# Earlier first scores and key factors in the attention section, and opening row transposes interleaved with the first column projection

A Trainium2 kernel in raw Bass, reviewed for correctness before it was run.

## The reference

~~~python
import jax
import jax.numpy as jnp
from jax import lax
import numpy as np
D_MODEL = 1024
BATCH = 1
SEQ = 256
DEPTH = 2
DEC_BATCH = 8
DEC_SEQ = 4
PAST_LEN = 2048
PAGE_SIZE = 128
POOL_WINDOWS = (2, 4, 8, 16)
N_POOL_GROUPS = len(POOL_WINDOWS)
POOL_GROUP = D_MODEL // 8
POOL_W = N_POOL_GROUPS * POOL_GROUP
POOL_STATE = max(POOL_WINDOWS) - 1
ATT_GROUPS = ((128, 1), (512, 4), (2048, 16))
N_ATT_GROUPS = len(ATT_GROUPS)
HEAD_DIM = 64
HEADS_PER_GROUP = D_MODEL // 128
N_ATT_HEADS = N_ATT_GROUPS * HEADS_PER_GROUP
GROUP_W = HEADS_PER_GROUP * HEAD_DIM
QKV_W = N_ATT_GROUPS * GROUP_W
ATT_OUT_W = GROUP_W
N_BRANCH = 2
IN_COLS = POOL_W + 3 * QKV_W + N_BRANCH * D_MODEL
Q_BLOCK = 128
ALIBI_MAX = 8.0
D_FF = ((8 * D_MODEL // 3 + 255) // 256) * 256
N_EXPERTS = 8
TOP_K = 2
D_FF_EXPERT = 7 * D_MODEL // 2
MOE_BLOCK_ROWS = 512
N_DENSE = (DEPTH + 1) // 2
N_MOE = DEPTH // 2
RMS_EPS = 1e-6
NEG_INF = -1e30
kernel_name = 'hybrid_pool_dilated_attn_decoder_step'
def rmsnorm(x, g):
    xf = x.astype(jnp.float32)
    y = xf * lax.rsqrt(jnp.mean(xf * xf, axis=-1, keepdims=True) + RMS_EPS)
    return (y * g.astype(jnp.float32)).astype(x.dtype)
def alibi_slopes():
    i = np.arange(1, N_ATT_HEADS + 1, dtype=np.float32)
    s = np.exp2(-ALIBI_MAX * i / N_ATT_HEADS).astype(np.float32)
    return jnp.asarray(s.reshape(N_ATT_GROUPS, HEADS_PER_GROUP))
def project(xn, w_in, q_gain, k_gain):
    b, l, _ = xn.shape
    z = xn @ w_in
    hs = (b, l, N_ATT_GROUPS, HEADS_PER_GROUP, HEAD_DIM)
    o = POOL_W
    u = z[..., :o]
    q = rmsnorm(z[..., o:o + QKV_W].reshape(hs), q_gain)
    k = rmsnorm(z[..., o + QKV_W:o + 2 * QKV_W].reshape(hs), k_gain)
    v = z[..., o + 2 * QKV_W:o + 3 * QKV_W].reshape(hs)
    gates = z[..., o + 3 * QKV_W:].reshape(b, l, N_BRANCH, D_MODEL)
    return u, q, k, v, gates
def causal_pool(u, pos):
    b, l, _ = u.shape
    uf = u.astype(jnp.float32)
    cp = jnp.concatenate([jnp.zeros((b, 1, POOL_W), jnp.float32), jnp.cumsum(uf, axis=1)], axis=1)
    means = []
    for gi, win in enumerate(POOL_WINDOWS):
        c = cp[..., gi * POOL_GROUP:(gi + 1) * POOL_GROUP]
        lagged = jnp.concatenate([jnp.zeros((b, win - 1, POOL_GROUP), jnp.float32), c[:, :l - win + 1]], axis=1)
        cnt = jnp.minimum(pos + 1, win).astype(jnp.float32)
        means.append((c[:, 1:] - lagged) / cnt[None, :, None])
    return jnp.concatenate(means, axis=-1) - uf
def pool_branch(u, pos, w_pool, pool_scale):
    b, l, _ = u.shape
    m = causal_pool(u, pos).reshape(b, l, N_POOL_GROUPS, POOL_GROUP)
    y = jnp.einsum('blgc,gcd->blgd', m, w_pool.astype(jnp.float32)).reshape(b, l, POOL_W)
    return (y * pool_scale.astype(jnp.float32)).astype(u.dtype)
def band_attention_prompt(q, k, v, dil, band, slopes):
    b, s, h, dh = q.shape
    l = s // dil
    nb = -(-l // Q_BLOCK)
    lp = nb * Q_BLOCK
    bb = b * dil
    def strided(t):
        return t.reshape(b, l, dil, h, dh).transpose(0, 2, 1, 3, 4).reshape(bb, l, h, dh).astype(jnp.float32)
    qs = jnp.pad(strided(q), ((0, 0), (0, lp - l), (0, 0), (0, 0))).reshape(bb, nb, Q_BLOCK, h, dh)
    def key_blocks(t):
        tp = jnp.pad(strided(t), ((0, 0), (Q_BLOCK, lp - l), (0, 0), (0, 0))).reshape(bb, nb + 1, Q_BLOCK, h, dh)
        return jnp.concatenate([tp[:, :-1], tp[:, 1:]], axis=2)
    kb, vb = key_blocks(k), key_blocks(v)
    qi = jnp.arange(Q_BLOCK)[:, None]
    kj = jnp.arange(2 * Q_BLOCK)[None, :]
    dist = qi - kj + Q_BLOCK
    key_idx = jnp.arange(nb)[:, None, None] * Q_BLOCK - Q_BLOCK + kj[None]
    valid = (dist >= 0) & (dist <= band) & (key_idx >= 0)
    sc = jnp.einsum('bnqhd,bnkhd->bnhqk', qs, kb) * (HEAD_DIM ** -0.5)
    sc = sc - slopes.astype(jnp.float32)[:, None, None] * (dist * dil).astype(jnp.float32)
    sc = jnp.where(valid[None, :, None], sc, NEG_INF)
    lse = jax.nn.logsumexp(sc, axis=-1)
    p = jnp.exp(sc - lse[..., None])
    o = jnp.einsum('bnhqk,bnkhd->bnqhd', p, vb).reshape(bb, lp, h, dh)[:, :l]
    o = o.reshape(b, dil, l, h, dh).transpose(0, 2, 1, 3, 4).reshape(b, s, h, dh)
    lse = lse.transpose(0, 1, 3, 2).reshape(bb, lp, h)[:, :l]
    lse = lse.reshape(b, dil, l, h).transpose(0, 2, 1, 3).reshape(b, s, h)
    return o, lse
def band_attention_sample(q, k_all, v_all, n_past, dil, band, slopes):
    t = q.shape[1]
    j = jnp.arange(band + 1)
    idx = n_past + jnp.arange(t)[:, None] - j[None, :] * dil
    valid = idx >= 0
    idx = jnp.maximum(idx, 0)
    kg = k_all[:, idx].astype(jnp.float32)
    vg = v_all[:, idx].astype(jnp.float32)
    sc = jnp.einsum('bthd,btjhd->bhtj', q.astype(jnp.float32), kg) * (HEAD_DIM ** -0.5)
    sc = sc - slopes.astype(jnp.float32)[:, None, None] * (j * dil).astype(jnp.float32)
    sc = jnp.where(valid, sc, NEG_INF)
    lse = jax.nn.logsumexp(sc, axis=-1)
    p = jnp.exp(sc - lse[..., None])
    o = jnp.einsum('bhtj,btjhd->bthd', p, vg)
    return o, lse.transpose(0, 2, 1)
def combine_groups(outs, lses):
    o = jnp.stack(outs, axis=0)
    w = jax.nn.softmax(jnp.stack(lses, axis=0), axis=0)
    y = jnp.sum(o * w[..., None], axis=0)
    return y.reshape(y.shape[0], y.shape[1], ATT_OUT_W)
def merge_branches(pool_o, att_o, gates, w_bp, w_ba, w_o):
    g = jax.nn.sigmoid(gates.astype(jnp.float32)).astype(pool_o.dtype)
    h = g[..., 0, :] * (pool_o @ w_bp) + g[..., 1, :] * (att_o @ w_ba)
    return h @ w_o
def swiglu_dense(x, w1, w3, w2):
    return (jax.nn.silu(x @ w1) * (x @ w3)) @ w2
def moe_rows_per_block(n_assign):
    r = 8
    while r < n_assign // N_EXPERTS and r < MOE_BLOCK_ROWS:
        r *= 2
    return r
def moe_swiglu(x, router_w, router_b, wg, wu, wd):
    shp = x.shape
    xf = x.reshape(-1, D_MODEL)
    n = xf.shape[0]
    logits = xf.astype(jnp.float32) @ router_w.astype(jnp.float32) + router_b.astype(jnp.float32)
    top_v, top_e = lax.top_k(logits, TOP_K)
    gate = jax.nn.softmax(top_v, axis=-1)
    a = n * TOP_K
    rows = moe_rows_per_block(a)
    n_blocks = -(-(a + N_EXPERTS * (rows - 1)) // rows)
    e_flat = top_e.reshape(-1)
    order = jnp.argsort(e_flat)
    e_sorted = e_flat[order]
    tok_sorted = (order // TOP_K).astype(jnp.int32)
    g_sorted = gate.reshape(-1)[order]
    counts = jnp.bincount(e_flat, length=N_EXPERTS)
    padded = (counts + rows - 1) // rows * rows
    start = jnp.cumsum(counts) - counts
    pend = jnp.cumsum(padded)
    pstart = pend - padded
    dest = pstart[e_sorted] + jnp.arange(a) - start[e_sorted]
    row_tok = jnp.full((n_blocks * rows,), n, dtype=jnp.int32).at[dest].set(tok_sorted)
    xb = jnp.concatenate([xf, jnp.zeros((1, D_MODEL), xf.dtype)], axis=0)[row_tok]
    xb = xb.reshape(n_blocks, rows, D_MODEL)
    blk_e = jnp.minimum(jnp.sum(jnp.arange(n_blocks)[:, None] * rows >= pend[None, :], axis=1), N_EXPERTS - 1)
    def expert_block(args):
        xblk, e = args
        return swiglu_dense(xblk, wg[e], wu[e], wd[e])
    yb = lax.map(expert_block, (xb, blk_e)).reshape(n_blocks * rows, D_MODEL)
    y = yb[dest] * g_sorted[:, None].astype(yb.dtype)
    out = jnp.zeros((n, D_MODEL), yb.dtype).at[tok_sorted].add(y)
    return out.reshape(shp)
def setup_inputs(seed: int = 0) -> dict:
    key = jax.random.key(seed)
    ks = jax.random.split(key, 32)
    f32 = jnp.float32
    def nrm(k, shape, scale):
        return jax.random.normal(k, shape, f32) * scale
    lw = [min(win, PAST_LEN) for win, _ in ATT_GROUPS]
    kvs = (HEADS_PER_GROUP, HEAD_DIM)
    return {
        'x_prompt': nrm(ks[0], (BATCH, SEQ, D_MODEL), 1.0),
        'x_sample': nrm(ks[1], (DEC_BATCH, DEC_SEQ, D_MODEL), 1.0),
        'state_pool': nrm(ks[2], (DEPTH, DEC_BATCH, POOL_STATE, POOL_W), 1.0),
        'cache_kv_g0': nrm(ks[3], (DEPTH, DEC_BATCH, lw[0], 2) + kvs, 1.0),
        'cache_kv_g1': nrm(ks[4], (DEPTH, DEC_BATCH, lw[1], 2) + kvs, 1.0),
        'cache_kv_g2': nrm(ks[5], (DEPTH, DEC_BATCH, lw[2], 2) + kvs, 1.0),
        'norm_attn': 1.0 + nrm(ks[6], (DEPTH, D_MODEL), 0.02),
        'w_in': nrm(ks[7], (DEPTH, D_MODEL, IN_COLS), D_MODEL ** -0.5),
        'q_norm': 1.0 + nrm(ks[8], (DEPTH, HEAD_DIM), 0.02),
        'k_norm': 1.0 + nrm(ks[9], (DEPTH, HEAD_DIM), 0.02),
        'w_pool': nrm(ks[10], (DEPTH, N_POOL_GROUPS, POOL_GROUP, POOL_GROUP), POOL_GROUP ** -0.5),
        'pool_scale': 1.0 + nrm(ks[11], (DEPTH, POOL_W), 0.02),
        'w_branch_pool': nrm(ks[12], (DEPTH, POOL_W, D_MODEL), POOL_W ** -0.5),
        'w_branch_attn': nrm(ks[13], (DEPTH, ATT_OUT_W, D_MODEL), ATT_OUT_W ** -0.5),
        'w_out': nrm(ks[14], (DEPTH, D_MODEL, D_MODEL), D_MODEL ** -0.5),
        'norm_ffn': 1.0 + nrm(ks[15], (DEPTH, D_MODEL), 0.02),
        'w1_dense': nrm(ks[16], (N_DENSE, D_MODEL, D_FF), D_MODEL ** -0.5),
        'w3_dense': nrm(ks[17], (N_DENSE, D_MODEL, D_FF), D_MODEL ** -0.5),
        'w2_dense': nrm(ks[18], (N_DENSE, D_FF, D_MODEL), D_FF ** -0.5),
        'router_w': nrm(ks[19], (N_MOE, D_MODEL, N_EXPERTS), D_MODEL ** -0.5),
        'router_b': nrm(ks[20], (N_MOE, N_EXPERTS), 0.01),
        'we_gate': nrm(ks[21], (N_MOE, N_EXPERTS, D_MODEL, D_FF_EXPERT), D_MODEL ** -0.5),
        'we_up': nrm(ks[22], (N_MOE, N_EXPERTS, D_MODEL, D_FF_EXPERT), D_MODEL ** -0.5),
        'we_down': nrm(ks[23], (N_MOE, N_EXPERTS, D_FF_EXPERT, D_MODEL), D_FF_EXPERT ** -0.5),
    }
def reference(x_prompt, x_sample, state_pool, cache_kv_g0, cache_kv_g1, cache_kv_g2,
              norm_attn, w_in, q_norm, k_norm, w_pool, pool_scale, w_branch_pool, w_branch_attn,
              w_out, norm_ffn, w1_dense, w3_dense, w2_dense, router_w, router_b,
              we_gate, we_up, we_down):
    slopes = alibi_slopes()
    caches = (cache_kv_g0, cache_kv_g1, cache_kv_g2)
    seq = x_prompt.shape[1]
    t_new = x_sample.shape[1]
    pos_p = jnp.arange(seq)
    pos_s = PAST_LEN - POOL_STATE + jnp.arange(POOL_STATE + t_new)
    xp, xs = x_prompt, x_sample
    pool_p, pool_s = [], []
    kv_p = [[] for _ in ATT_GROUPS]
    kv_s = [[] for _ in ATT_GROUPS]
    for layer in range(DEPTH):
        u, q, k, v, gates = project(rmsnorm(xp, norm_attn[layer]), w_in[layer], q_norm[layer], k_norm[layer])
        pool_o = pool_branch(u, pos_p, w_pool[layer], pool_scale[layer])
        outs, lses = [], []
        for gi, (win, dil) in enumerate(ATT_GROUPS):
            o, l = band_attention_prompt(q[:, :, gi], k[:, :, gi], v[:, :, gi], dil, win // dil, slopes[gi])
            outs.append(o)
            lses.append(l)
            keep = min(win, seq)
            kv_p[gi].append(jnp.stack([k[:, -keep:, gi], v[:, -keep:, gi]], axis=2))
        pool_p.append(u[:, -POOL_STATE:])
        att_o = combine_groups(outs, lses).astype(xp.dtype)
        xp = xp + merge_branches(pool_o, att_o, gates, w_branch_pool[layer], w_branch_attn[layer], w_out[layer])
        u, q, k, v, gates = project(rmsnorm(xs, norm_attn[layer]), w_in[layer], q_norm[layer], k_norm[layer])
        ext = jnp.concatenate([state_pool[layer].astype(u.dtype), u], axis=1)
        pool_o = pool_branch(ext, pos_s, w_pool[layer], pool_scale[layer])[:, POOL_STATE:]
        outs, lses = [], []
        for gi, (win, dil) in enumerate(ATT_GROUPS):
            c = caches[gi][layer].astype(k.dtype)
            n_past = c.shape[1]
            k_all = jnp.concatenate([c[:, :, 0], k[:, :, gi]], axis=1)
            v_all = jnp.concatenate([c[:, :, 1], v[:, :, gi]], axis=1)
            o, l = band_attention_sample(q[:, :, gi], k_all, v_all, n_past, dil, win // dil, slopes[gi])
            outs.append(o)
            lses.append(l)
            kv_s[gi].append(jnp.stack([k[:, :, gi], v[:, :, gi]], axis=2))
        pool_s.append(ext[:, -POOL_STATE:])
        att_o = combine_groups(outs, lses).astype(xs.dtype)
        xs = xs + merge_branches(pool_o, att_o, gates, w_branch_pool[layer], w_branch_attn[layer], w_out[layer])
        i = layer // 2
        if layer % 2 == 0:
            xp = xp + swiglu_dense(rmsnorm(xp, norm_ffn[layer]), w1_dense[i], w3_dense[i], w2_dense[i])
            xs = xs + swiglu_dense(rmsnorm(xs, norm_ffn[layer]), w1_dense[i], w3_dense[i], w2_dense[i])
        else:
            xp = xp + moe_swiglu(rmsnorm(xp, norm_ffn[layer]), router_w[i], router_b[i], we_gate[i], we_up[i], we_down[i])
            xs = xs + moe_swiglu(rmsnorm(xs, norm_ffn[layer]), router_w[i], router_b[i], we_gate[i], we_up[i], we_down[i])
    return (xp, xs,
            jnp.stack(pool_p), jnp.stack(pool_s),
            jnp.stack(kv_p[0]), jnp.stack(kv_s[0]),
            jnp.stack(kv_p[1]), jnp.stack(kv_s[1]),
            jnp.stack(kv_p[2]), jnp.stack(kv_s[2]))
_drawn_inputs = setup_inputs
def setup_inputs(seed=0):
    import zlib
    import numpy as np
    out = dict(_drawn_inputs(seed))
    spreads = {}
    factors = {'q_norm': 4.111, 'k_norm': 3.532, 'router_b': 2.983}
    for name, (base, spread) in spreads.items():
        noise = np.random.default_rng([zlib.crc32(name.encode()), seed]).standard_normal(out[name].shape)
        drawn = base * np.exp(spread * noise) if base else spread * noise
        out[name] = jnp.asarray(drawn.astype(out[name].dtype))
    for name, factor in factors.items():
        out[name] = (out[name] * factor).astype(out[name].dtype)
    return out
~~~

## The kernel before

This version passed the check below.

Parts that the change does not touch are left out, as marked.

~~~python
import numpy as np
from contextlib import ExitStack
import concourse.bass as bass
from concourse import mybir
from concourse.alu_op_type import AluOpType as ALU
F32 = mybir.dt.float32
I32 = mybir.dt.int32
U32 = mybir.dt.uint32
F32R = mybir.dt.float32r
ACT = mybir.ActivationFunctionType
AX = mybir.AxisListType
PART = 128
D = 1024
KT = D // PART
SEQ, DB, DS = 256, 8, 4
NS = DB * DS
T = SEQ + NS
LAYERS = 2
H, HD, G = 8, 64, 3
GW = H * HD
J = GW // PART
QKV = G * GW
HEADS = G * H
QUAD = 32
POOL_W = 512
PG = POOL_W // PART
IN_COLS = POOL_W + 3 * QKV + 2 * D
WINDOWS = (2, 4, 8, 16)
DIL = (1, 4, 16)
SPAN = (128, 512, 2048)
PAST = 2048
STATE = 15
FF = 2816
FT = FF // PART
NE, FE = 8, 3584
ET = FE // PART
EPS = 1e-6
MASKED = 1e33
NEG = -1e30
CH = 2048
RING = 5
SRING = 2
UNIT, UNITS_HELD = 512, 24
HB = 2
BH = DB // HB
ROWS = BH * DS * H
TT = ((0, 128), (128, 128), (256, 32))
SLOTS = 96
SB = SLOTS // QUAD
BLOCKS = 3
EW = (384, 512)
EA = (0, EW[0])
EXTRA = NE * (BLOCKS - 1)
ITEMS = NE + EXTRA
LOW, HIGH = 41216, 11984
SLOPES = np.exp2(-8.0 * np.arange(1, G * H + 1) / (G * H)).astype(np.float32).reshape(G, H)
def shape_constants():
# ... lines 58 to 62 left out
    for at, g, d in ((0, 0, 2 * p - keys), (SEQ, 0, 2 * p + 1 - keys), (2 * SEQ, 1, 2 * (p - f)), (2 * SEQ + PART, 2, 2 * (p - f))):
        ok = (d >= 0) & (d <= SPAN[g]) & (d % DIL[g] == 0)
        dist[:, at:at + d.shape[1]] = np.where(ok, d, MASKED)
    inv = np.zeros((PART, PG, 16))
    for g, w in enumerate(WINDOWS):
        inv[:, g] = 1.0 / np.minimum(np.arange(16) + 1, w)
# ... lines 69 to 90 left out
V_BEHIND = (2, 3, 3, 3, 3, 2, 2, 0)
# ... lines 92 to 98 left out
V_STEPS = value_steps()
def chunk_kinds():
    steps = ["W" if kind == "G" else "C" for kind, _ in V_STEPS]
    return ["W"] * N_IN + ["C"] * (N_CACHE // 2) + steps + ["W"] * (KT + N_DENSE)
class Tally:
    def __init__(self, sem, layer, before=0):
# ... lines 105 to 107 left out
class Banks:
    def __init__(self):
        self.where, self.uses, self.turn = {}, [0] * 8, {}
    def put(self, name, pool=tuple(range(8))):
        n = self.turn.get(pool, 0)
        self.turn[pool] = n + 1
        bank = pool[n % len(pool)]
        self.where[name] = (bank, self.uses[bank])
        self.uses[bank] += 1
KPOOL, ST_BANKS, O_BANKS, UPOOL, UKPOOL = (0, 1, 2, 3), (5, 4), (6, 7), (0, 1, 2, 3, 4), (6, 7)
def prompt_units():
    return [(j, qt) for j in range(J) for qt in range(2)]
UNITS = prompt_units()
NU = len(UNITS)
BLOCK_AT, BLOCK_W = (0, 256, 384), (256, 128, 128)
ACT_SCALED = 2
K_STORES = [(g, tt) for g in range(G) for tt in range(3) if (g, tt) != (0, 0)]
def cache_tiles():
    out = [(0, b, 0, b, None) for b in range(BH)]
    for g in (1, 2):
        for t in range(DS):
            out += [(1 + DS * (g - 1) + t, b, g, b, t) for b in range(BH)]
    return out
TILES = cache_tiles()
NT = len(TILES)
NQ = NT // BH
CACHE_SLOTS = 8
def copied_by_act(m):
    left = HB * NT - m
    return left in (8, 7, 6, 5, 4, 2) or left > 11 and m % 2 == 0
FIRST_STEP = 2
def step_tiles(v, part):
    at = BH * (v - FIRST_STEP) + 2 * part
    return [m for m in (at, at + 1) if 0 <= m < NT]
REST = step_tiles(NU, 1)[-1] + 1
SCORES_AT = 34
K_HOMES = 4
MAX_AT, EXP_AT, SCALE_AT, PT_AT = 3, 6, 9, 14
EX0_GATE = 4
AFTER = {5: [("ut", 0)], 7: [("ut", 1)], 9: [("st", 0)], 27: [("yp", c) for c in range(PG)]}
for _i in range(3):
    AFTER[16 + 2 * _i] = [("bc", 4 * _i + _x) for _x in range(4)]
    AFTER.setdefault(28 + 2 * _i, []).extend([("bc", 12 + 4 * _i + _x) for _x in range(4)])
ROW_TILES = {31: [("kt", 0), ("vt", 0)], 32: [("vt", 1)], 34: [("kt", 1)], 35: [("kt", 2), ("vt", 2)]}
for _n, _kinds in ROW_TILES.items():
    for _kind, _g in _kinds:
        AFTER.setdefault(_n, []).extend((_kind, _g, tt) for tt in range(3) if (_kind, _g, tt) != ("kt", 0, 0))
MEAN_AT = (14, 18, 22, 26)
SIX, SUMS = (0, 1, 2, 3, 4, 5), (6, 7)
def section_pre():
    return [(("xs", k), (1, 2, 3, 4, 5, 6, 7)) for k in range(KT)] + [(("x", tt, hf), (5, 6, 7)) for hf in range(2) for tt in range(3)]
def column_job(n):
    return ("z", n) if n < 24 else ("zv", n - 24)
def section_attention():
    js = [(("ssq", 0), None)]
    js += [(("u", c), None) for c in range(PG)]
    for n in range(36):
        if n in (2, 14):
            js.append((("hs", n // 12), SUMS))
        js.append((column_job(n), SIX))
        js += [(job, SIX) for job in AFTER.get(n, [])]
        if n == SCORES_AT:
            js += [(("S", 0, he), SUMS) for he in range(2)]
    for v in range(NU + 1):
# ... lines 172 to 179 left out
    for half in range(HB):
        js.append((("ss", half), ST_BANKS))
        for n in range(0 if half else REST, NT):
            js.append((("kT", half, n), KPOOL))
            if half == 1 and n == PT_AT:
                js += [(("pt", 0), KPOOL), (("pn", 0), KPOOL)]
    js += [(("OS", half), O_BANKS) for half in range(HB)]
# ... lines 187 to 208 left out
GATE_BANKS, UP_BANKS, PAIR, FOUR, ALL = (0, 1, 2), (3, 4, 5), (6, 7), (6, 7, 4, 5), tuple(range(8))
# ... lines 210 to 232 left out
N_GAIN = 2 * KT + PG + 2
N_IN = (IN_COLS - 2 * D) // 256
N_CACHE = 2 * HB * (1 + 2 * BH)
N_MERGE = 3 * KT // 2 + KT // 2
N_ATT = N_IN + N_CACHE + N_MERGE
N_UP, N_DOWN = 2 * (FF // 256), FT // 2
N_DENSE = N_UP + N_DOWN
N_LAYER = N_ATT + N_DENSE
N_EXPERT = 4 * KT + ET // 2
def expert_chunks():
    size = [4 * EW[c // (2 * KT)] if c < 4 * KT else CH for c in range(N_EXPERT)]
    at, out, held = 0, [], []
    for c in list(range(N_EXPERT)) * 2:
        n = size[c] // UNIT
        assert at + n <= UNITS_HELD
        last = max([i for i, (a, k) in enumerate(held) if a < at + n and at < a + k], default=None)
        if len(held) >= N_EXPERT:
            out.append((UNIT * at, size[c], last - N_EXPERT))
# ... lines 251 to 254 left out
E_CHUNKS = expert_chunks()
E_SEMS = N_EXPERT // 2
C_CACHE, C_MERGE, C_UP, C_DOWN = N_IN, N_IN + N_CACHE, N_ATT, N_ATT + N_UP
assert N_LAYER % RING == 0 and N_EXPERT % E_SEMS == 0
N_SMALL = 7
R_CHOSEN, R_GAP = 17, 18
RPAD = 32
U_STORES = 1 + DB
KINDS = chunk_kinds()
C_OF = [c for c, kind in enumerate(KINDS) if kind == "W"]
W_OF = {c: w for w, c in enumerate(C_OF)}
NW_LAYER, NW_ATT = len(C_OF), sum(kind == "W" for kind in KINDS[:N_ATT])
NW = NW_LAYER + NW_ATT
CACHE_ORDER = {c: n for n, c in enumerate(c for c, kind in enumerate(KINDS) if kind == "C")}
CACHE_CHUNK = list(CACHE_ORDER)
W_MERGE, W_BRANCH, W_OUT, W_UP, W_DOWN = N_IN, N_IN + KT, N_IN + 3 * KT // 2, NW_ATT, NW_ATT + N_UP
# ... lines 271 to 274 left out
DMAS = [1] * (N_IN + N_CACHE + KT) + [2] * (KT // 2) + [1] * (KT // 2 + N_DENSE)
# ... lines 276 to 278 left out
def build(nc, io):
# ... lines 280 to 282 left out
    moe_start = [p + l + a for p, l, a in zip(pre_uses, layer_uses, plans["att"][2])]
    mplans = plan([("prep", section_moe_prep() + section_four(0, UP_BANKS)), ("first", section_moe_item(False, True)),
                   ("steady", section_moe_item(True, True)), ("last", section_moe_item(True, False)),
                   ("extra", section_moe_gather() + section_moe_item(False, False))])
    ctx = ExitStack()
    with ctx:
        sem = lambda name: ctx.enter_context(nc.semaphore(name))
        low_part = ctx.enter_context(nc.sbuf_tensor("low_part", [PART, LOW], F32))
        high_part = ctx.enter_context(nc.sbuf_tensor("high_part", [PART, HIGH], F32))
        psum = ctx.enter_context(nc.psum_tensor("psum", [PART, 8, 512], F32))
        place = {"at": 0}
        def take(n, at=None):
            if at is None:
                at = place["at"]
                place["at"] = at + -(-n // 8) * 8
            return at
        def view(at, *shape):
            n = int(np.prod(shape))
            assert at + n <= LOW or LOW <= at and at + n <= LOW + HIGH, (at, n)
            flat = low_part[:, at:at + n] if at < LOW else high_part[:, at - LOW:at - LOW + n]
            if len(shape) == 1:
# ... lines 304 to 350 left out
        UW = 16 + SEQ + DB * (STATE + DS)
# ... lines 352 to 585 left out
        def through_extras(e, item, at_end=None):
            e.wait_ge(flags_ready, 1)
            items = e.value_load(flags_i[0:1, 2, EXTRA - 1:EXTRA], min_val=NE, max_val=ITEMS)
            with e.If(items > NE):
                with e.Fori(0, EXTRA) as x:
                    flag = e.value_load(flags_i[0:1, 0, bass.ds(x, 1)], min_val=0, max_val=1)
                    seq = e.value_load(flags_i[0:1, 1, bass.ds(x, 1)], min_val=NE, max_val=ITEMS - 1)
                    with e.If(flag > 0):
                        item(x, seq, "extra")
                if at_end is not None:
                    at_end()
        def place_queries(e, half, he):
# ... lines 598 to 609 left out
        def _(e):
# ... lines 611 to 627 left out
            def send_attention(L):
                for c in range(N_IN):
                    send(L, c, [(view(slot(c), KT, 256), columns(io["w_in"][L], 256 * c))])
                    if (L, c) == (0, 1):
# ... lines 632 to 680 left out
            def send_item(ex, seq):
                down = io["we_down"][0, ex].rearrange("(f p) n -> p f n", p=PART)
                for c in range(N_EXPERT):
                    at, n, last_held = E_CHUNKS[c]
                    if isinstance(seq, int) and seq == 0 and at + n > RING * CH:
                        e.wait_ge(split_used, NW)
                    e.wait_ge(expert_used, seq * N_EXPERT + N_EXPERT + last_held + 1)
# ... lines 688 to 705 left out
            def store_again():
# ... lines 707 to 709 left out
                e.wait_ge(y_stored, 96)
            through_extras(e, lambda x, seq, kind: send_item(x // (BLOCKS - 1), seq), store_again)
            e.wait_ge(y_stored, 48)
        @block.tensor
        def _(e):
            done = []
            def signal(r, inc):
                if inc is not None:
                    r.then_inc(inc, 1)
                elif done:
                    r.then_inc(done.pop(0), 1)
            def mm(out, lhsT, rhs, start, stop, inc=None, mixed=False):
                signal(e.matmul(out, lhsT, rhs, start=start, stop=stop, skip_group_check=mixed), inc)
            def mm3(out, lhsT, rhs, start, stop, inc=None):
                for n, (a, b) in enumerate(((0, 0), (0, 1), (1, 0))):
                    mm(out, lhsT[a], rhs[b], start and n == 0, stop and n == 2, inc if n == 2 else None)
            def turn(out, in_, inc=None):
                signal(e.transpose(out, in_, ident[0:in_.shape[0], 0:in_.shape[0]]), inc)
# ... lines 728 to 734 left out
                if k == 0:
                    S.wait_free(e, ("ssq", 1))
                e.wait_ge(sq_ready.sem, sq_ready.at(L, 8 + k + 1))
                mm(S.ps(("ssq", 1))[:, 0:T], ones, work[:, k, :], k == 0, k == KT - 1,
                   full[S.bank(("ssq", 1))] if k == KT - 1 else None)
            def router_tile(k):
                job = ("rl", 0)
                if k == 0:
                    prep.wait_free(e, job)
                    e.wait_ge(router_scaled, KT)
                att_sec(1).wait_read(e, ("wo", k))
                mm(prep.ps(job)[0:RPAD, 0:T], router[:, k, :], xT[:, k, :], k == 0, k == KT - 1, mixed=True)
                e.wait_ge(sq_ready.sem, sq_ready.at(1, 8 + k + 1))
                mm(prep.ps(job)[RPAD:2 * RPAD, 0:T], ones[:, 0:RPAD], work[:, k, :], k == 0, k == KT - 1,
                   full[prep.bank(job)] if k == KT - 1 else None, mixed=True)
            def chunk(L, w):
                e.wait_ge(lo_ready, L * NW_LAYER + w + 1)
                return w_split[(L * NW_LAYER + w) % SRING]
            def project(S, job, w, rhs, n=KT, normed=None, merged=None):
                S.wait_free(e, job)
                for k in range(n):
                    if normed is not None:
                        e.wait_ge(xl_ready.sem, normed + k + 1)
                    if merged is not None:
                        e.wait_ge(ml_ready.sem, merged + k + 1)
                    mm3(S.ps(job)[:, 0:T], [w(0, k), w(1, k)], [rhs[0][:, k, :], rhs[1][:, k, :]], k == 0, k == n - 1,
                        full[S.bank(job)] if k == n - 1 else None)
            def turn_x(tt, hf):
                job, n = ("x", tt, hf), TT[tt][1]
                pre.wait_free(e, job)
                for i in range(4):
                    turn(pre.ps(job)[:, i * 128:i * 128 + n], x_raw[0:n, tt, (4 * hf + i) * 128:(4 * hf + i + 1) * 128],
                         full[pre.bank(job)] if i == 3 else None)
            e.wait_ge(ident_loaded, 16)
            e.wait_ge(gains_loaded, 16 * N_SMALL)
            att_sec(0).wait_free(e, ("ssq", 0))
            turn(att_sec(0).ps(("ssq", 0))[:, 0:LAYERS * N_GAIN], gain_raw[0:LAYERS * N_GAIN, :], full[att_sec(0).bank(("ssq", 0))])
            e.wait_ge(rows_scaled, 3)
            for k in range(KT):
                pre.wait_free(e, ("xs", k))
                for tt, (a, n) in enumerate(TT):
                    turn(pre.ps(("xs", k))[:, a:a + n], x_scaled[0:n, tt, 128 * k:128 * (k + 1)],
                         full[pre.bank(("xs", k))] if tt == 2 else None)
            e.wait_ge(ones_set, 3)
            xn_parts = [xn_split[:, 0], xn_split[:, 1]]
            def attention(L):
                S = att_sec(L)
                if L == 1:
                    ssq(L, S, 0)
                def column_tile(job, c, normed=None):
                    w = chunk(L, c // 2).rearrange("p a (k n) -> p a k n", k=KT)
                    project(S, job, lambda a, k: w[:, a, k, 128 * (c % 2):128 * (c % 2 + 1)], xn_parts, normed=normed)
                    if c % 2 == 1:
                        done.append(split_used)
                def head_sums(c):
                    job, row = ("hs", c // 12), c % 12 // 4
                    if row == 0:
                        S.wait_free(e, job)
                    if (L, c) == (0, 0):
                        e.wait_ge(small_loaded, 16)
                    e.wait_ge(hsq_ready.sem, hsq_ready.at(L, c + 4))
                    for i in range(4):
                        mm(S.ps(job)[QUAD * i:QUAD * (i + 1), 0:T], band[:, QUAD - 2 * row:2 * QUAD - 2 * row],
                           head_sq[:, (c + i) % KT, :], row == 0, row == 2,
                           full[S.bank(job)] if (row, i) == (2, 3) else None, mixed=True)
                def head_factors(c):
                    if c == 0:
                        e.wait_ge(spread_loaded, 16 * (L + 1))
                    e.wait_ge(hrstd_ready.sem, hrstd_ready.at(L, c // 12 + 1))
                    for i in range(4):
                        S.wait_free(e, ("bc", c + i))
                    row = c % 12 // 4
                    for i in range(4):
                        p = slice(QUAD * i, QUAD * (i + 1))
                        mm(S.ps(("bc", c + i))[:, 0:T], v_tok[p, 0, 2, 128 * row:128 * (row + 1)],
                           head_rms[p, c // 12, :], True, True, full[S.bank(("bc", c + i))])
                def turn_rows(job, tile, a, n, count=4, strided=False):
                    S.wait_free(e, job)
                    for i in range(count):
# ... lines 814 to 816 left out
                def scores(v):
# ... lines 818 to 820 left out
                    for g in range(G):
                        at, w = BLOCK_AT[g], BLOCK_W[g]
                        for he in range(2):
                            p = slice(64 * he, 64 * he + 64)
                            keys = kT[p, 4 * g + j, 0:SEQ]
                            mm(S.ps(("S", v, he))[:, at:at + w], tile_tokens(qT[p, 4 * g + j, 0:SEQ], qt),
                               tile_tokens(keys, qt) if g else keys, True, True,
                               full[S.bank(("S", v, he))] if g == G - 1 else None)
                for c in range(PG):
                    column_tile(("u", c), c, xl_ready.at(L, 0) if c == 0 else None)
                    if L == 0 and c < 2:
                        for tt in range(3):
                            turn_x(tt, c)
                for n in range(36):
                    column_tile(column_job(n), PG + n)
                    if 5 <= n < 26 and n % 4 == 1:
                        head_sums(n - 5)
                    for job in AFTER.get(n, []):
                        kind, i = job[0:2]
                        if kind == "bc":
                            if i % 4 == 0:
                                head_factors(i)
                        elif job == ("ut", 0):
                            S.wait_read(e, ("u", PG - 1))
                            turn_rows(job, lambda k: uflat[:, k, 16:16 + SEQ], SEQ - STATE, STATE)
                        elif job == ("ut", 1):
                            turn_rows(job, lambda k: u_new[:, k, :], 0, NS)
                        elif kind == "st":
                            S.wait_free(e, job)
                            e.wait_ge(state_loaded, 16 * (L + 1))
                            for k in range(PG):
                                turn(S.ps(job)[:, 120 * k:120 * (k + 1)], stateraw[0:120, 128 * k:128 * (k + 1)],
                                     full[S.bank(job)] if k == PG - 1 else None)
                        elif kind == "yp":
                            e.wait_ge(wpool_loaded, 16 * (L + 1))
                            S.wait_free(e, job)
                            e.wait_ge(mean_ready.sem, mean_ready.at(L, 2 * i + 2))
                            mm(S.ps(job)[:, 0:T], w_pool[:, i, :], pooled[:, i, :], True, True, full[S.bank(job)])
                        elif kind == "kt":
                            S.wait_read(e, ("bc", 12 + 4 * i + 3))
                            turn_rows(job, lambda k: kT[:, 4 * i + k, :], *TT[job[2]])
                        else:
                            S.wait_read(e, ("zv", 4 * i + 3))
                            turn_rows(job, lambda k: vT[i][:, k, :], *TT[job[2]], strided=i > 0 and job[2] < 2)
                    if n == SCORES_AT:
                        S.wait_read(e, ("bc", 23))
                        scores(0)
                def turn_probs(v):
# ... lines 869 to 907 left out
                def score_new(half):
# ... lines 909 to 911 left out
                    for g in range(G):
                        for j in range(J):
                            mm(S.ps(job)[:, 160 * g + 128:160 * (g + 1)],
                               q_all[:, 4 * g + j].rearrange("p b t h -> p (b t h)"), kT[:, 4 * g + j, SEQ:T],
                               g == 0 and j == 0, False, mixed=True)
                def score_chunk(q):
                    half, n0 = q // NQ, q % NQ * BH
# ... lines 919 to 921 left out
                    for j in range(J):
                        for n in range(n0, n0 + BH):
# ... lines 924 to 929 left out
                            mm(S.ps(job)[32 * b:32 * b + 32, 160 * g:160 * g + 128], qs,
                               cacheT[L][(BH * q + b) % CACHE_SLOTS][:, j, :], False, (n0 + BH, j) == (NT, J - 1), inc, mixed=True)
                def turn_s_probs(half):
                    e.wait_ge(s_p.sem, s_p.at(L, half + 1))
# ... lines 934 to 939 left out
                LAG = 2
# ... lines 941 to 1022 left out
            def ffn():
                S = dense_sec
# ... lines 1025 to 1047 left out
            P = prep
# ... lines 1049 to 1096 left out
            def item(i, seq, kind):
                I = item_sec(seq, kind)
# ... lines 1099 to 1139 left out
                def four_outputs(i):
# ... lines 1141 to 1143 left out
                    for f in (2 * i, 2 * i + 1):
                        at, x = hidden_place(f)
                        at = 128 * at + QUAD * x
                        for r in range(SB):
                            job, last = ("ed", r // 2), f == ET - 1 and r in (1, 2)
                            for y in range(4):
                                mm(I.ps(job)[QUAD * y:QUAD * (y + 1), 256 * (r % 2):256 * (r % 2 + 1)], hT[:, r, at:at + QUAD],
                                   w[:, f % 2, 256 * y:256 * (y + 1)], (f, r % 2) == (0, 0), f == ET - 1,
                                   full[I.bank(job)] if last and y == 3 else None, mixed=True)
                    done.append(expert_used)
                for k in range(KT):
                    if kind == "first":
                        if k + 2 < KT:
                            gather_four(P, 0, k + 2)
                        P.wait_read(e, ("xa", 0, k))
                    if kind == "steady" and i == 4:
                        item_sec(0, "first").wait_read(e, ("xa", 1, k))
                    four_columns(0, 0, k)
                    if kind == "first":
                        if k == 0:
                            e.wait_ge(m_hot, 6)
                        gather_four(I, 1, k)
                    if k in (1, 3, 5) and kind in ("steady", "last"):
                        if k == 1:
                            for bank in PAIR:
# ... lines 1169 to 1186 left out
                for i in range(ET // 2):
# ... lines 1188 to 1191 left out
                    if i == 2:
                        for r in range(SB):
                            turn_hidden(1, r)
                if not ahead:
                    I.wait_read(e, ("ed", 0))
                    I.wait_read(e, ("ed", 1))
                    for tt in range(3):
                        combine("co", tt)
                    assert not done
            through_items(e, item)
            through_extras(e, item)
        @block.scalar
        def _(e):
# ... lines 1205 to 1210 left out
            def norm(L, S, i, w, after=None):
                for k in range(KT if i == 0 else 0):
                    if after is not None:
                        square(after, "fd", k)
                    else:
# ... lines 1216 to 1246 left out
            def first_norm():
# ... lines 1248 to 1255 left out
                e.wait_ge(first_rstd, 2)
                e.activation(x_scaled[0:NS, 2, :], x_raw[0:NS, 2, :], ACT.Copy, scale=rstd_first[0:NS, 2:3]).then_inc(rows_scaled, 1)
                split_high(0, 0)
                e.wait_ge(gain_ready.sem, gain_ready.at(0, 1))
# ... lines 1260 to 1264 left out
            def attention(L):
                S = att_sec(L)
# ... lines 1267 to 1275 left out
                def scale(u):
                    e.wait_ge(rden_ready.sem, rden_ready.at(L, u + 1))
                    e.activation(probs[u % 4], probs[u % 4], ACT.Copy, scale=stats[:, 32 + u:33 + u]).then_inc(p_first.sem, 1)
                split_high(L, 2)
                for n in range(37):
                    if n % 2 == 0 and n // 2 + 3 < N_IN:
                        split_high(L, n // 2 + 3)
                    c = n - 1
                    if 0 <= c < 24:
                        if c == 20:
                            e.wait_ge(u_stored, 16 * U_STORES * (L + 1))
                        S.wait_full(e, ("z", c))
                        e.activation(head_sq[:, c % KT, :], S.ps(("z", c))[:, 0:T], ACT.Square).then_inc(hsq_ready.sem, 1)
                        S.freed(e.activation(qT[:, c, :] if c < 12 else kT[:, c - 12, :], S.ps(("z", c))[:, 0:T], ACT.Copy),
                                ("z", c))
                    elif c >= 24:
                        v = c - 24
                        copy(S, ("zv", v), vT[v // 4][:, v % 4, :], S.ps(("zv", v))[:, 0:T])
                        if c == 35:
                            soften(0)
                            soften(1)
                    if c in (13, 25):
                        job = ("hs", (c - 13) // 12)
                        S.wait_full(e, job)
                        S.freed(e.activation(head_rms[:, job[1], :], S.ps(job)[:, 0:T], ACT.Sqrt,
                                             bias=eps[:, 0:1], scale=1.0 / HD), job)
                    for job in AFTER.get(c, []):
                        if job[0] == "vt":
                            _, g, tt = job
                            count = TT[tt][1]
                            copy(S, job, v_tok[0:count, tt, g, :], S.ps(job)[0:count])
                def cache_copy(m):
                    if copied_by_act(m):
                        wait_cache_slot(e, L, S, m)
                        copy(S, ("kT", m // NT, m % NT), cacheT[L][m % CACHE_SLOTS], S.ps(("kT", m // NT, m % NT))
                             .rearrange("p (j m) -> p j m", j=J))
                scale(0)
# ... lines 1313 to 1335 left out
                for n in range(KT):
# ... lines 1337 to 1346 left out
                    elif n == 2:
                        S.wait_read(e, ("yp", PG - 1))
                        e.activation(branch_split[0][:, 0], poolT, ACT.Copy).then_inc(bh_ready.sem, 1)
                for i in range(KT // 2):
# ... lines 1351 to 1361 left out
            def merge_high(e, L, c):
                e.wait_ge(merged_ready.sem, merged_ready.at(L, c + 1))
                e.activation(merged_split[0][:, c, :], merged[:, c, :], ACT.Copy).then_inc(mh_ready.sem, 1)
            def sample_exp(e, L, half):
                e.wait_ge(s_max.sem, s_max.at(L, half + 1))
# ... lines 1367 to 1380 left out
            def ffn():
                S = dense_sec
# ... lines 1383 to 1407 left out
            P = prep
# ... lines 1409 to 1436 left out
            def item(i, seq, kind):
                I = item_sec(seq, kind)
# ... lines 1439 to 1470 left out
        def _(e):
# ... lines 1472 to 1528 left out
            e.wait_ge(first_rstd, 2)
            e.tensor_scalar(x_scaled[:, 0, :], x_raw[:, 0, :], rstd_first[:, 0:1], None, ALU.mult).then_inc(rows_scaled, 1)
            copy(att_sec(0), ("ssq", 0), gains, att_sec(0).ps(("ssq", 0))[:, 0:LAYERS * N_GAIN])
            att_sec(0).wait_read(e, ("ssq", 0))
            u_all = uflat[:, :, 16 + SEQ:].rearrange("p g (b s) -> p g b s", b=DB)
            def attention(L):
                S = att_sec(L)
                at = 0
                for count in (KT, KT, PG, 1, 1):
                    r = e.tensor_copy(gain[:, at:at + count], gains[:, LAYERS * at + L * count:LAYERS * at + (L + 1) * count])
                    at += count
# ... lines 1540 to 1547 left out
                e.wait_ge(ones_set, 3 + L)
                for c in range(PG):
                    if c == 2:
                        split_low(L, 2)
# ... lines 1552 to 1556 left out
                    S.freed(e.tensor_copy(u_all[:, c, :, STATE:], ps[:, SEQ:T].rearrange("p (b t) -> p b t", b=DB)), job)
                    if L == 0 and c < 2:
                        for tt in range(3):
                            x_tiles(tt, c)
# ... lines 1561 to 1579 left out
                    j, qt = UNITS[v]
                    job, p = ("S", v, he), probs[u % 4]
                    S.wait_full(e, job)
                    for g in range(G):
                        at, w = BLOCK_AT[g], BLOCK_W[g]
                        table = SEQ * qt if g == 0 else 2 * SEQ + PART * (g - 1)
                        r = e.scalar_tensor_tensor(out=p[:, at:at + w], in0=dist[:, table:table + w],
                                                   scalar=-float(SLOPES[g, 2 * j + he]), in1=S.ps(job)[:, at:at + w],
                                                   op0=ALU.mult, op1=ALU.add)
                    S.freed(r, job)
                    S.wait_read(e, job)
                    e.tensor_reduce(stats[:, u:u + 1], p, AX.X, ALU.max, negate=True).then_inc(max_ready.sem, 1)
                def inverted(u):
                    e.wait_ge(exp_ready.sem, exp_ready.at(L, u + 1))
                    e.reciprocal(stats[:, 32 + u:33 + u], stats[:, 16 + u:17 + u]).then_inc(rden_ready.sem, 1)
                rows = 0
                for n in range(37):
                    c = n - 1
                    pooled_first = ("yp", 0) in AFTER.get(c, [])
                    if n % 2 == 0 and n // 2 + 3 < N_IN and not pooled_first:
                        split_low(L, n // 2 + 3)
                    if c == SCORES_AT + 1:
                        inverted(0)
                        inverted(1)
                    if c in (13, 25):
                        half = (c - 13) // 12
                        S.wait_read(e, ("hs", half))
                        e.reciprocal(head_rms[:, half, :], head_rms[:, half, :]).then_inc(hrstd_ready.sem, 1)
                    for job in AFTER.get(c, []):
                        kind, i = job[0:2]
                        if kind == "bc":
                            S.wait_full(e, job)
                            S.wait_read(e, ("z", i))
                            t, g = (qT[:, i, :], q_gain) if i < 12 else (kT[:, i - 12, :], gain[:, N_GAIN - 1:N_GAIN])
                            S.freed(e.scalar_tensor_tensor(out=t, in0=t, scalar=g, in1=S.ps(job)[:, 0:T],
                                                           op0=ALU.mult, op1=ALU.mult), job)
                        elif job == ("ut", 0):
                            copy(S, job, utok[0][0:STATE, :], S.ps(job)[0:STATE])
                        elif job == ("ut", 1):
                            copy(S, job, utok[1][0:NS, :], S.ps(job)[0:NS])
                        elif kind == "st":
                            S.wait_full(e, job)
                            for g in range(PG):
                                r = e.tensor_copy(u_all[:, g, :, 0:STATE], S.ps(job)[:, 120 * g:120 * (g + 1)]
                                                  .rearrange("p (b s) -> p b s", b=DB))
                            S.freed(r, job)
                        elif kind == "yp":
                            S.wait_full(e, job)
                            S.freed(e.tensor_scalar(poolT[:, i, :], S.ps(job)[:, 0:T], gain[:, 16 + i:17 + i], None, ALU.mult), job)
                        elif kind == "kt":
                            count = TT[job[2]][1]
                            if rows >= K_HOMES:
                                e.wait_ge(k_stored[rows % K_HOMES], 16 * (L * (len(K_STORES) // K_HOMES) + rows // K_HOMES))
                            copy(S, job, k_tok[rows % K_HOMES][0:count], S.ps(job)[0:count])
                            rows += 1
                    if pooled_first:
                        split_low(L, n // 2 + 3)
                    if c in MEAN_AT:
                        mean(MEAN_AT.index(c))
                    if c == SCORES_AT:
                        biased(0)
                        biased(1)
                def cache_copy(m):
                    if not copied_by_act(m):
                        wait_cache_slot(e, L, S, m)
                        copy(S, ("kT", m // NT, m % NT), cacheT[L][m % CACHE_SLOTS], S.ps(("kT", m // NT, m % NT))
                             .rearrange("p (j m) -> p j m", j=J))
                for v in range(NU + 1):
                    for he in range(2):
                        if v + 1 < NU:
                            biased(2 * (v + 1) + he)
                        if he == 1 and v + 1 < NU:
                            inverted(2 * (v + 1))
                        for m in step_tiles(v, he):
# ... lines 1654 to 1707 left out
                def merge_low(c):
                    e.wait_ge(mh_ready.sem, mh_ready.at(L, c + 1))
                    e.tensor_tensor(merged_split[1][:, c, :], merged[:, c, :], merged_split[0][:, c, :].bitcast(F32), ALU.subtract)\
                        .then_inc(ml_ready.sem, 1)
                for n in range(KT):
# ... lines 1713 to 1745 left out
            def ffn():
                S = dense_sec
# ... lines 1748 to 1766 left out
            P = prep
# ... lines 1768 to 1860 left out
            def item(i, seq, kind):
                I = item_sec(seq, kind)
# ... lines 1863 to 1938 left out
        def _(e):
# ... lines 1940 to 1944 left out
            e.wait_ge(first_rstd, 2)
            e.tensor_scalar(x_scaled[:, 1, :], x_raw[:, 1, :], rstd_first[:, 1:2], 1.0, ALU.mult, ALU.mult).then_inc(rows_scaled, 1)
            def attention(L):
                S = att_sec(L)
# ... lines 1949 to 1952 left out
                if L == 1:
                    e.wait_ge(router_loaded, 32)
                    e.wait_ge(gain_ready.sem, gain_ready.at(1, 2))
                    for k in range(KT):
                        e.tensor_scalar(router[:, k, :], router[:, k, :], gain[:, KT + k:KT + k + 1], 1.0, ALU.mult, ALU.mult)\
                            .then_inc(router_scaled, 1)
                S.wait_read(e, ("ut", 0))
                e.dma_start(io["pool_prompt"][L, 0], utok[0][0:STATE, :]).then_inc(u_stored, 16)
                S.wait_read(e, ("ut", 1))
                for b in range(DB):
                    e.dma_start(io["pool_sample"][L, b, STATE - DS:STATE, :], utok[1][DS * b:DS * (b + 1), :])\
                        .then_inc(u_stored, 16)
                S.wait_read(e, ("st", 0))
                n = 0
                for g in range(PG):
# ... lines 1968 to 2040 left out
_INS = ["x_prompt", "x_sample", "state_pool", "cache_kv_g0", "cache_kv_g1", "cache_kv_g2", "norm_attn", "w_in", "q_norm",
        "k_norm", "w_pool", "pool_scale", "w_branch_pool", "w_branch_attn", "w_out", "norm_ffn", "w1_dense", "w3_dense",
        "w2_dense", "router_w", "router_b", "we_gate", "we_up", "we_down"]
_OUTS = [("y_prompt", (1, SEQ, D)), ("y_sample", (DB, DS, D)), ("pool_prompt", (LAYERS, 1, STATE, POOL_W)),
# ... lines 2045 to 2047 left out
def kernel(**inputs):
# ... lines 2049 to 2054 left out
    io = {n[3:]: nc.dram_tensor(n, a.shape, mybir.dt.from_np(a.dtype), kind="ExternalInput").ap() for n, a in arrays.items()}
    for name, shape in _OUTS:
        io[name] = nc.dram_tensor("out_" + name, shape, F32, kind="ExternalOutput").ap()
# ... lines 2058 to 2061 left out
~~~

## The change

The change shortens the serial parts of the attention section. Key head factors move to steps 27, 28 and 30, so the first unit's scores can start at step 32, with its exponentials and reciprocals following one step later. The pooling products move back to step 33. At the kernel's start only three scaled-row tiles are transposed up front, and the other five are transposed three steps ahead inside the first `u` projection, so the normalisation splits overlap with matmuls.

~~~diff
--- before.py
+++ after.py
@@ -139,16 +139,17 @@
 def step_tiles(v, part):
     at = BH * (v - FIRST_STEP) + 2 * part
     return [m for m in (at, at + 1) if 0 <= m < NT]
 REST = step_tiles(NU, 1)[-1] + 1
-SCORES_AT = 34
+SCORES_AT = 32
 K_HOMES = 4
 MAX_AT, EXP_AT, SCALE_AT, PT_AT = 3, 6, 9, 14
 EX0_GATE = 4
-AFTER = {5: [("ut", 0)], 7: [("ut", 1)], 9: [("st", 0)], 27: [("yp", c) for c in range(PG)]}
+AFTER = {5: [("ut", 0)], 7: [("ut", 1)], 9: [("st", 0)], 33: [("yp", c) for c in range(PG)]}
+KEY_FACTORS_AT = (27, 28, 30)
 for _i in range(3):
     AFTER[16 + 2 * _i] = [("bc", 4 * _i + _x) for _x in range(4)]
-    AFTER.setdefault(28 + 2 * _i, []).extend([("bc", 12 + 4 * _i + _x) for _x in range(4)])
+    AFTER.setdefault(KEY_FACTORS_AT[_i], []).extend([("bc", 12 + 4 * _i + _x) for _x in range(4)])
 ROW_TILES = {31: [("kt", 0), ("vt", 0)], 32: [("vt", 1)], 34: [("kt", 1)], 35: [("kt", 2), ("vt", 2)]}
 for _n, _kinds in ROW_TILES.items():
     for _kind, _g in _kinds:
         AFTER.setdefault(_n, []).extend((_kind, _g, tt) for tt in range(3) if (_kind, _g, tt) != ("kt", 0, 0))
@@ -749,12 +750,14 @@
                    full[prep.bank(job)] if k == KT - 1 else None, mixed=True)
             def chunk(L, w):
                 e.wait_ge(lo_ready, L * NW_LAYER + w + 1)
                 return w_split[(L * NW_LAYER + w) % SRING]
-            def project(S, job, w, rhs, n=KT, normed=None, merged=None):
+            def project(S, job, w, rhs, n=KT, normed=None, merged=None, turned=False):
                 S.wait_free(e, job)
                 for k in range(n):
                     if normed is not None:
+                        if turned and k + 3 < KT:
+                            turn_scaled(k + 3)
                         e.wait_ge(xl_ready.sem, normed + k + 1)
                     if merged is not None:
                         e.wait_ge(ml_ready.sem, merged + k + 1)
                     mm3(S.ps(job)[:, 0:T], [w(0, k), w(1, k)], [rhs[0][:, k, :], rhs[1][:, k, :]], k == 0, k == n - 1,
@@ -768,23 +771,26 @@
             e.wait_ge(ident_loaded, 16)
             e.wait_ge(gains_loaded, 16 * N_SMALL)
             att_sec(0).wait_free(e, ("ssq", 0))
             turn(att_sec(0).ps(("ssq", 0))[:, 0:LAYERS * N_GAIN], gain_raw[0:LAYERS * N_GAIN, :], full[att_sec(0).bank(("ssq", 0))])
-            e.wait_ge(rows_scaled, 3)
-            for k in range(KT):
+            def turn_scaled(k):
                 pre.wait_free(e, ("xs", k))
                 for tt, (a, n) in enumerate(TT):
                     turn(pre.ps(("xs", k))[:, a:a + n], x_scaled[0:n, tt, 128 * k:128 * (k + 1)],
                          full[pre.bank(("xs", k))] if tt == 2 else None)
+            e.wait_ge(rows_scaled, 3)
+            for k in range(3):
+                turn_scaled(k)
             e.wait_ge(ones_set, 3)
             xn_parts = [xn_split[:, 0], xn_split[:, 1]]
             def attention(L):
                 S = att_sec(L)
                 if L == 1:
                     ssq(L, S, 0)
                 def column_tile(job, c, normed=None):
                     w = chunk(L, c // 2).rearrange("p a (k n) -> p a k n", k=KT)
-                    project(S, job, lambda a, k: w[:, a, k, 128 * (c % 2):128 * (c % 2 + 1)], xn_parts, normed=normed)
+                    project(S, job, lambda a, k: w[:, a, k, 128 * (c % 2):128 * (c % 2 + 1)], xn_parts, normed=normed,
+                            turned=L == 0 and normed is not None)
                     if c % 2 == 1:
                         done.append(split_used)
                 def head_sums(c):
                     job, row = ("hs", c // 12), c % 12 // 4
@@ -1290,9 +1296,9 @@
                                 ("z", c))
                     elif c >= 24:
                         v = c - 24
                         copy(S, ("zv", v), vT[v // 4][:, v % 4, :], S.ps(("zv", v))[:, 0:T])
-                        if c == 35:
+                        if c == SCORES_AT + 1:
                             soften(0)
                             soften(1)
                     if c in (13, 25):
                         job = ("hs", (c - 13) // 12)
@@ -1594,10 +1600,10 @@
                     e.reciprocal(stats[:, 32 + u:33 + u], stats[:, 16 + u:17 + u]).then_inc(rden_ready.sem, 1)
                 rows = 0
                 for n in range(37):
                     c = n - 1
-                    pooled_first = ("yp", 0) in AFTER.get(c, [])
-                    if n % 2 == 0 and n // 2 + 3 < N_IN and not pooled_first:
+                    factors_first = c in KEY_FACTORS_AT
+                    if n % 2 == 0 and n // 2 + 3 < N_IN and not factors_first:
                         split_low(L, n // 2 + 3)
                     if c == SCORES_AT + 1:
                         inverted(0)
                         inverted(1)
@@ -1631,9 +1637,9 @@
                             if rows >= K_HOMES:
                                 e.wait_ge(k_stored[rows % K_HOMES], 16 * (L * (len(K_STORES) // K_HOMES) + rows // K_HOMES))
                             copy(S, job, k_tok[rows % K_HOMES][0:count], S.ps(job)[0:count])
                             rows += 1
-                    if pooled_first:
+                    if factors_first and n % 2 == 0 and n // 2 + 3 < N_IN:
                         split_low(L, n // 2 + 3)
                     if c in MEAN_AT:
                         mean(MEAN_AT.index(c))
                     if c == SCORES_AT:
~~~

## The check

The check is the build for the chip, then a run in the instruction-level simulator with its race detector on. The run must end, and the outputs must be finite and agree with the reference within bounds. The ways it can end:

A. it passes
B. a data race: two accesses to the same memory (SBUF, PSUM or DRAM) that nothing orders, a PSUM bank conflict among them
C. a semaphore race: a wait that different increments can meet, or an increment or clear that is not ordered with a wait and can change what the wait sees
D. deadlock or hang: instructions wait on each other for ever, whether the build finds the cycle, the simulator stops, or the run times out
E. NaN or inf turns up in an output or on the way
F. wrong values: finite, but they differ from the reference by more than the check allows
G. a read of memory that was never written or still holds another tile's data, or an access out of bounds
H. the build refuses the kernel: no space, an operand or instruction that the hardware rules do not allow, or a check of the builder such as low-precision accumulation
I. the chip stops the program with an error

## The review, before the run

**Opening transposes and PSUM banks (least trust).** `section_pre` is unchanged: eight `("xs", k)` jobs go round the seven banks `(1, 2, 3, 4, 5, 6, 7)`. `Banks.put` takes `pool[n % len(pool)]`, so xs 0 to xs 6 get banks 1 to 7 and xs 7 wraps to bank 1, as its second use.

The bank of `("u", 0)` follows from the code shown, although `plan` is hidden.
- `ssq` and the four `u` jobs share the default pool of eight, in that order.
- The tensor queue waits for `("ssq", 0)` before any pre job, so its bank can have no pre use. That leaves only bank 0.
- `u` 0 to 3 therefore take banks 1 to 4. This agrees with the `x` jobs, interleaved after `u` 0 and `u` 1, being confined to 5, 6 and 7.

Bank 1 is thus planned as xs 0, xs 7, u 0. Uses before the attention section count from `pre_uses`, as `moe_start` shows, so `wait_free` for `u` 0 needs two frees of bank 1.

Before the change all eight xs tiles were issued first, so both frees came. Now the tensor queue does this:
1. `turn_scaled(0)`, `(1)` and `(2)` use banks 1, 2 and 3.
2. After `ones_set`, `column_tile(("u", 0), ...)` enters `project`, which begins with `S.wait_free(e, job)`.
3. Only then comes the loop with `turn_scaled(k + 3)`. xs 7 is issued at k = 4.

The readers free xs 0, giving one free of bank 1. The second can only follow the transpose of xs 7, which stands behind this wait in the same in-order queue. The tensor engine waits for ever, and the readers of xs 3 starve. Moving the wait would not suffice: xs 7 would then land in the bank where `u` 0 is accumulating.

**Split ring around the moved key factors.** At c = 27, n = 28, DVE consumes bc 12..15 before `split_low(17)`; `factors_first` does that. c = 28 and 30 fall on odd n, which have no split. The `split_used` pending after tile 27 is popped by tile 28's first matmul, because the bc matmuls carry their own increment. Safe.

**Six-bank pool, by position (a job waits for the one six earlier).**
- zv 4 is 47 and waits for 41, zv 2, copied by ACT at n = 27.
- bc 16..19 are 48..51 and wait for zv 3 and bc 12..14.
- bc 20..23 are 54..57 and wait for bc 16..19.
- yp is 69..72 and waits for vt 0's last tile, zv 8 and two vt 1 tiles. All come from ACT work that does not wait on yp.
- No cycle found.

**Scores at 32.** `S.wait_read(e, ("bc", 23))` covers keys issued at step 30. Banks 6 and 7 were last `hs` 0 and 1, freed before the factors. ACT softens at c = 33 and DVE biases at c = 32, then inverts at c = 33. The order max, exp, reciprocal holds.

**Row tiles.** kt 0 at 31 needs bc 15, kt 1 at 34 needs bc 19, and kt 2 at 35 needs bc 23. All are earlier. vt waits are unchanged.

**Pooling at 33.** `mean_ready` is counted, the last mean is at c = 26, and ACT still waits for the last yp. If `pooled` shared storage with `probs`, the longer lifetime would matter. The layout is not shown, and the run stops long before that.

**Closure, shapes, numerics.** `turn_scaled` is defined after `project` but before its first call. Only layer 0's `u` 0 sets `turned`. The transpose operands and arithmetic are unchanged.

Chances: A 6, B 3, C 1, D 86, E 1, F 1, G 1, H 1, I 0.

Forecast: D.

## The result

The version deadlocked.

~~~text
DeadlockException: Deadlock detected!
simulate(): machine quiescent with 12 timeline(s) still parked — deadlock:
  core 0 I-1576: parked on SemWait { wait: SyncWait { sync_type: semaphore, id: 109, ant_name: Some("psum_free1"), wait_mode: sem_ge_imm, wait_value: Some(3), wait_reg: None }, receive_overhead_ns: 12 }
  core 0 I-18567: parked on SemWait { wait: SyncWait { sync_type: semaphore, id: 104, ant_name: Some("psum_full4"), wait_mode: sem_ge_imm, wait_value: Some(1), wait_reg: None }, receive_overhead_ns: 8 }
  core 0 I-18569: parked on DeviceAcquire { device: Engine { engine: Activation, component: WAIT_STAGE }, role: OTHER, parts: DeviceParts { mask: 65535, mode: 0 } }
  core 0 I-18571: parked on DeviceAcquire { device: Engine { engine: Activation, component: WAIT_STAGE }, role: OTHER, parts: DeviceParts { mask: 65535, mode: 0 } }
  core 0 I-18573: parked on DeviceAcquire { device: Engine { engine: Activation, component: WAIT_STAGE }, role: OTHER, parts: DeviceParts { mask: 65535, mode: 0 } }
  core 0 I-18575: parked on DeviceAcquire { device: Engine { engine: Activation, component: WAIT_STAGE }, role: OTHER, parts: DeviceParts { mask: 65535, mode: 0 } }
  core 0 I-18577: parked on DeviceAcquire { device: Engine { engine: Activation, component: WAIT_STAGE }, role: OTHER, parts: DeviceParts { mask: 65535, mode: 0 } }
  core 0 I-18579: parked on DeviceAcquire { device: Engine { engine: Activation, component: WAIT_STAGE }, role: OTHER, parts: DeviceParts { mask: 65535, mode: 0 } }
  core 0 I-20311: parked on SemWait { wait: SyncWait { sync_type: semaphore, id: 176, ant_name: Some("xn_high_ready"), wait_mode: sem_ge_imm, wait_value: Some(4), wait_reg: None }, receive_overhead_ns: 7 }
  core 0 I-20313: parked on DeviceAcquire { device: Engine { engine: DVE, component: WAIT_STAGE }, role: OTHER, parts: DeviceParts { mask: 65535, mode: 0 } }
  core 0 I-22697: parked on SemWait { wait: SyncWait { sync_type: semaphore, id: 108, ant_name: Some("psum_free0"), wait_mode: sem_ge_imm, wait_value: Some(4), wait_reg: None }, receive_overhead_ns: 8 }
  core 0 I-78: parked on SemWait { wait: SyncWait { sync_type: semaphore, id: 155, ant_name: Some("chunk_low_ready"), wait_mode: sem_ge_imm, wait_value: Some(2), wait_reg: None }, receive_overhead_ns: 0 }
  Core 0: PE waits for ACT, ACT waits for PE.
  The program has branches, so an instruction said to be still to come may never run.
[cut]
~~~

## The repair

A later version passed the same check. Against the failing version:

~~~diff
--- before.py
+++ after.py
@@ -155,19 +155,19 @@
         AFTER.setdefault(_n, []).extend((_kind, _g, tt) for tt in range(3) if (_kind, _g, tt) != ("kt", 0, 0))
 MEAN_AT = (14, 18, 22, 26)
 SIX, SUMS = (0, 1, 2, 3, 4, 5), (6, 7)
 def section_pre():
     return [(("xs", k), (1, 2, 3, 4, 5, 6, 7)) for k in range(KT)] + [(("x", tt, hf), (5, 6, 7)) for hf in range(2) for tt in range(3)]
 def column_job(n):
     return ("z", n) if n < 24 else ("zv", n - 24)
 def section_attention():
     js = [(("ssq", 0), None)]
-    js += [(("u", c), None) for c in range(PG)]
+    js += [(("u", c), (c,)) for c in range(PG)]
     for n in range(36):
         if n in (2, 14):
             js.append((("hs", n // 12), SUMS))
         js.append((column_job(n), SIX))
         js += [(job, SIX) for job in AFTER.get(n, [])]
         if n == SCORES_AT:
             js += [(("S", 0, he), SUMS) for he in range(2)]
     for v in range(NU + 1):
         if v + 1 < NU:
~~~

## Why

**The fault.** `("u", 0)` keeps a PSUM bank that it shares with a transpose which the change places behind its own wait. `section_pre` gives the eight `("xs", k)` jobs the banks `(1, 2, 3, 4, 5, 6, 7)` in turn, so xs 0 and xs 7 both get bank 1. `section_attention` had `js += [(("u", c), None) for c in range(PG)]`. With `ssq` first in the default pool, `u` 0 falls on bank 1, after both.

**The order on the tensor queue.**
1. `for k in range(3): turn_scaled(k)` issues xs 0, 1 and 2 into banks 1, 2 and 3.
2. `column_tile(("u", 0), ...)` enters `project`, whose first line is `S.wait_free(e, job)`. This is the waiter.
3. The loop after it holds `turn_scaled(k + 3)`. It would issue xs 3 at k = 0 and xs 7 at k = 4. The use of bank 1 that must be freed, xs 7, is therefore later in code order than the wait, on the same queue.

Before the change all eight transposes stood ahead of the wait, so their readers could free bank 1.

**The message.** xs 3 belongs to bank 4, and ACT is parked on `psum_full4` for value 1, so xs 3 was never transposed. The only `psum_free1` wait of the tensor queue between xs 2 and xs 3 is that of `u` 0, which identifies the parked wait for value 3. DVE waits for `xn_high_ready` 4, the fourth high part, which fits ACT stopping at k = 3. The tool's last lines agree: "PE waits for ACT, ACT waits for PE". The waits on `psum_free0` and `chunk_low_ready` fit queues held up behind these.

**The repair.** The only changed line is `js += [(("u", c), (c,)) for c in range(PG)]`. It puts `u` 0 in bank 0, whose earlier user `ssq` was transposed before any xs tile and is freed by the DVE copy into `gains`. The wait of `u` 0 then depends on nothing behind it.

While `u` 0 accumulates in bank 0, xs 3 to xs 7 go to banks 4, 5, 6, 7 and 1, so no transpose enters its bank. `u` 1 takes bank 1, but by then xs 7 has been issued inside `u` 0. `u` 2 and `u` 3 take banks 2 and 3, last used by xs 1 and xs 2.

This cures the fault; the wait still protects the bank. Moving `wait_free` behind the transposes, with the matmuls still interleaved among them, would not have been a cure, since xs 7 would have had to use bank 1 around an open accumulation there (not run).

**Not involved.** The repair leaves `SCORES_AT`, `KEY_FACTORS_AT`, the moved `yp` jobs, the moved `soften` calls and `factors_first` as they are, and that version passed.

**Not settled.** xs 0 and xs 7 account for two frees of bank 1, yet the wait is for 3. One more increment must be counted somewhere in lines left out. The value 4 on `psum_free0` would show the same surplus of one if it is the read wait for `("ut", 0)` (`ssq`, z 0, ut 0), but the message does not name that instruction's job. Which engine frees an xs tile is also not printed. Neither changes the cycle.

## On a chip

Yes, a chip should hang as well: the wait needs an increment that can only follow a transpose behind it on the same queue. This rests on the code and on two pages of the Trainium skill: "TensorE: Matmul & The Clock Gate" says matmuls keep program order and only weight loads are pulled ahead, and "Debugging Trainium Hangs" lists unsatisfiable semaphore waits as a cause of hangs. No chip run is shown.

## The review in hindsight

The forecast and the mechanism were right. The deciding step was to lay out the banks with numbers, "Bank 1 is thus planned as xs 0, xs 7, u 0", and then to notice that `S.wait_free(e, job)` comes before the loop that issues xs 7. Deriving bank 0 for `ssq` from the fact that the earlier version passed with that wait ahead of every pre job stood in for the hidden planner, and the printed `psum_free1` confirms it. "The readers of xs 3 starve" matches the ACT wait on `psum_full4`.

One figure differs from the printed one: the review says `u` 0 "needs two frees of bank 1", while the tool prints 3. The two were counted from the visible uses alone, and the surplus comes from lines left out. Two is right for the planned uses that can be seen, but as a semaphore value it was not established; "every planned free before it, xs 7's included" would have been enough. The argument does not depend on the number.

## What to carry to other kernels

When work is moved from ahead of a loop to inside it, list every wait that now stands before the moved work on the same queue, and check whether any of them needs what the moved work produces. For PSUM banks handed out in turn, write out the bank of each job including the wrap: seven banks for eight tiles is enough to tie the last tile to the first bank. If a new interleaving lets two jobs overlap, look first at giving them separate banks in the plan, and then check the waits of those banks again; here, weakening the wait would have put a transpose into a bank where an accumulation is open.
